# A change to a kernel

A Trainium2 kernel in raw Bass. Each change is traced through the code before it is run; then its result is given, and at the end why.

## The inputs

From the reference program:

~~~python
D_MODEL = 1024
BATCH = 1
SEQ = 512
DEPTH = 2
HEAD_DIM = 64
N_GROUPS = D_MODEL // HEAD_DIM
N_MEM_HEADS = 4
N_MIX_HEADS = N_GROUPS - N_MEM_HEADS
D_MIX = N_MIX_HEADS * HEAD_DIM
D_MEM = N_MEM_HEADS * HEAD_DIM
CHUNK = 128
Q_BLOCK = 128
N_MEM_TOKENS = 256
D_FF = 4 * D_MODEL
N_A_LAYERS = DEPTH - DEPTH // 2
N_B_LAYERS = DEPTH // 2
DN_ALPHA = (2 * DEPTH) ** 0.25
DN_BETA = (8 * DEPTH) ** -0.25
LN_EPS = 1e-5
kernel_name = "yoco_gmlp_fox_memory_hybrid"
_drawn_inputs = setup_inputs
def setup_inputs(seed: int = 0) -> dict:
    key = jax.random.key(seed)
    ks = jax.random.split(key, 20)
    f32 = jnp.float32
    d = D_MODEL
    nrm = lambda k, shp: jax.random.normal(k, shp, f32)
    x = nrm(ks[0], (BATCH, SEQ, d))
    mem = nrm(ks[1], (BATCH, N_MEM_TOKENS, d))
    a_w_in = nrm(ks[2], (N_A_LAYERS, d, 2 * D_MIX + D_MEM)) * d ** -0.5
    a_sgu_ln_g = 1.0 + 0.02 * nrm(ks[3], (N_A_LAYERS, D_MIX))
    a_sgu_ln_b = 0.02 * nrm(ks[4], (N_A_LAYERS, D_MIX))
    a_w_s = nrm(ks[5], (N_A_LAYERS, N_MIX_HEADS, CHUNK, CHUNK)) * (0.5 * CHUNK ** -0.5)
    a_b_s = 1.0 + 0.02 * nrm(ks[6], (N_A_LAYERS, N_MIX_HEADS, CHUNK))
    kv_wk = nrm(ks[7], (d, D_MIX)) * d ** -0.5
    kv_wv = nrm(ks[8], (d, D_MIX)) * d ** -0.5 * DN_BETA
    kv_wf = nrm(ks[9], (d, N_MIX_HEADS)) * d ** -0.5
    kv_w = jnp.concatenate([kv_wk, kv_wv, kv_wf], axis=-1)
    kv_b_f = jnp.linspace(1.0, 6.0, N_MIX_HEADS, dtype=f32) + 0.01 * nrm(ks[10], (N_MIX_HEADS,))
    b_w_q = nrm(ks[11], (N_B_LAYERS, d, D_MIX + D_MEM)) * d ** -0.5
    mk = nrm(ks[12], (DEPTH, d, D_MEM)) * d ** -0.5
    mv = nrm(ks[13], (DEPTH, d, D_MEM)) * d ** -0.5 * DN_BETA
    mem_w_kv = jnp.concatenate([mk, mv], axis=-1)
    w_o = nrm(ks[14], (DEPTH, D_MIX + D_MEM, d)) * (D_MIX + D_MEM) ** -0.5 * DN_BETA
    ln_g = 1.0 + 0.02 * nrm(ks[15], (DEPTH, 2, d))
    ln_b = 0.02 * nrm(ks[16], (DEPTH, 2, d))
    w_up = nrm(ks[17], (DEPTH, d, D_FF)) * d ** -0.5
    w_down = nrm(ks[18], (DEPTH, D_FF, d)) * D_FF ** -0.5 * DN_BETA
    return {"x": x, "mem": mem, "a_w_in": a_w_in, "a_sgu_ln_g": a_sgu_ln_g,
            "a_sgu_ln_b": a_sgu_ln_b, "a_w_s": a_w_s, "a_b_s": a_b_s,
            "kv_w": kv_w, "kv_b_f": kv_b_f, "b_w_q": b_w_q, "mem_w_kv": mem_w_kv,
            "w_o": w_o, "ln_g": ln_g, "ln_b": ln_b, "w_up": w_up, "w_down": w_down}
def setup_inputs(seed=0):
    import zlib
    import numpy as np
    out = dict(_drawn_inputs(seed))
    spreads = {}
    factors = {'mem': 4.469, 'a_sgu_ln_g': 28.711, 'a_sgu_ln_b': 29.714, 'a_b_s': 8.0, 'mem_w_kv': 3.627}
    for name, (base, spread) in spreads.items():
        noise = np.random.default_rng([zlib.crc32(name.encode()), seed]).standard_normal(out[name].shape)
        drawn = base * np.exp(spread * noise) if base else spread * noise
        out[name] = __import__('jax').numpy.asarray(drawn.astype(out[name].dtype))
    for name, factor in factors.items():
        out[name] = (out[name] * factor).astype(out[name].dtype)
    return out
~~~

## The kernel

This version passes the check below. Parts that the changes do not touch are left out, as marked.

~~~python
from contextlib import ExitStack
import concourse.bass as bass
from concourse import mybir
from concourse.alu_op_type import AluOpType as ALU
ACT = mybir.ActivationFunctionType
AX = mybir.AxisListType
F32 = mybir.dt.float32
F32R = mybir.dt.float32r
P = 128
HALF = P // 2
MASKED = -1.0e37
LN_EPS = 1e-5
class Pos:
    def __init__(self, base, trip=None, step=0):
        self.base, self.trip, self.step = base, trip, step
    def at(self, off=0, mul=1):
        n = self.base * mul + off
        return n if self.trip is None else self.trip * (self.step * mul) + n
    def half(self, off=0):
        n = (self.base + off) // 2
        return n if self.trip is None else self.trip * (self.step // 2) + n
    def plus(self, off):
        return Pos(self.base + off, self.trip, self.step)
    def times(self, mul, off=0):
        return Pos(self.base * mul + off, self.trip, self.step * mul)
    @property
    def slot(self):
        return self.base % 2
def wait(engine, semaphore, value):
    if not (isinstance(value, int) and value <= 0):
        engine.wait_ge(semaphore, value)
def trunk_kernel(nc, x, mem, a_w_in, a_sgu_ln_g, a_sgu_ln_b, a_w_s, a_b_s, kv_w, kv_b_f, b_w_q,
                 mem_w_kv, w_o, ln_g, ln_b, w_up, w_down, out):
    _, T, D = x.shape
    M = mem.shape[1]
    KT = D // P
    TT = T // P
    MT = M // P
    HEADS = a_w_s.shape[1]
    PAIRS = HEADS // 2
    DMIX = HEADS * HALF
    MEMPAIRS = (D - DMIX) // P
# ... lines 43 to 45 left out
    ALPHA = float(2 * w_up.shape[0]) ** 0.25
# ... lines 47 to 54 stand in the diff
    G_UP = [[32, 56], [116, 140]]
# ... lines 56 to 64 left out
    EARLY_UNITS = LEAD_UNITS + [22, 118, 26, 27, 28, 29, 30, 31, 92, 93, 94, 122, 123, 124, 125]
# ... lines 66 to 76 stand in the diff
        def psum(name):
            return ctx.enter_context(nc.psum_tensor(name, [P, 512], F32))
        def sem(name):
            return ctx.enter_context(nc.semaphore(name))
        base = [(nc.sbuf_base + 63) // 64 * 64]
        def put(name, shape, dtype, offset=None):
            size = 4
            for n in shape[1:]:
                size *= n
            if offset is None:
                offset = base[0]
                base[0] += (size + 63) // 64 * 64
            assert offset + size <= nc.sbuf_usable_end, (name, offset + size)
            return nc.alloc_sbuf_tensor_at(name, shape, dtype, offset=offset)
        K1 = 1024
        X0 = base[0]
        x_hi = put("x_hi", [P, KT, T], F32R)
        x_lo = put("x_lo", [P, KT, T], F32R)
# ... lines 95 to 102 left out
        ident = put("ident", [P, P], F32)
# ... lines 104 to 107 left out
        eps = put("eps", [P, 1], F32)
        par_raw = put("par_raw", [64, P], F32)
        par = put("par", [P, 64], F32)
# ... lines 111 to 113 left out
        sgu_stats = put("sgu_stats", [P, TT, PAIRS // 2, 6], F32)
        sgu_mv = put("sgu_mv", [P, TT, 2], F32)
        sgu_root = put("sgu_root", [P, TT], F32)
        sgu_rstd = put("sgu_rstd", [P, TT], F32)
        wf_raw = put("wf_raw", [P, KT, HEADS], F32)
        wf_hi = put("wf_hi", [P, KT, HEADS], F32R)
        wf_lo = put("wf_lo", [P, KT, HEADS], F32R)
        bf_row = put("bf_row", [P, HEADS], F32)
        v_tmp = put("v_tmp", [P, 2, T], F32)
        probs = put("probs", [P, 2, T], F32)
        top = base[0] + (128 - base[0]) % 512
        mix_hi = put("mix_hi", [P, KT, T], F32R, top)
        mix_lo = put("mix_lo", [P, KT, T], F32R, top + 16 * K1)
        qm = put("qm", [P, 2 * MEMPAIRS, T], F32R, top + 32 * K1)
        A0 = top + 40 * K1
        u_t = put("u_t", [P, PAIRS, T], F32, A0)
# ... lines 130 to 148 stand in the diff
        ks = put("ks", [P, 2, 2, T], F32R, A0 + 16 * K1)
        kc = put("kc", [P, 2, 2, T], F32R, A0 + 24 * K1)
        v_hi = put("v_hi", [P, 2, TT, P], F32R, A0 + 32 * K1)
        v_lo = put("v_lo", [P, 2, TT, P], F32R, A0 + 36 * K1)
# ... lines 153 to 208 left out
        tr = [psum("tr0"), psum("tr1")]
        pv = [psum("pv0"), psum("pv1")]
# ... lines 211 to 216 left out
        w_used = sem("w_used")
        part_done = sem("part_done")
        proj_free = [sem("proj_free0"), sem("proj_free1")]
        qk_hi = sem("qk_hi")
        fox_q_hi, fox_k_hi, k_copied = sem("fox_q_hi"), sem("fox_k_hi"), sem("k_copied")
        tr_done, tr_hi, tr_free = sem("tr_done"), sem("tr_hi"), sem("tr_free")
        x_hi_ready, x_ready = sem("x_hi_ready"), sem("x_ready")
        x_turned, x_out = sem("x_turned"), sem("x_out")
        mem_landed, x_landed = ([sem(f"{name}_landed{c}") for c in range(2)] for name in ("mem", "x"))
        mem2_landed, ws_landed = sem("mem2_landed"), sem("ws_landed")
        par_landed, sgu_landed, wf_landed = sem("par_landed"), sem("sgu_landed"), sem("wf_landed")
        const_ready, const_r, ws_masked = sem("const_ready"), sem("const_r"), sem("ws_masked")
        pool_step = sem("pool_step")
        bn_counted = sem("bn_counted")
        bn_step, zn_ready, zg_ready = sem("bn_step"), sem("zn_ready"), sem("zg_ready")
        bs_cleared, bs_hi, bs_ready = sem("bs_cleared"), sem("bs_hi"), sem("bs_ready")
        z_hi_ready, z_ready = sem("z_hi_ready"), sem("z_ready")
        sgu_done, sgu_gated = sem("sgu_done"), sem("sgu_gated")
# ... lines 235 to 237 left out
        pv_done, mix_hi_ready, mix_ready = sem("pv_done"), sem("mix_hi_ready"), sem("mix_ready")
# ... lines 239 to 245 left out
        shift_out, pre_shifted = sem("shift_out"), sem("pre_shifted")
# ... lines 247 to 253 stand in the diff
        y_done, y_stored = sem("y_done"), sem("y_stored")
# ... lines 255 to 331 left out
        def _(sp):
            def load(b, source):
                wait(sp, w_split, b.at(-1))
                sp.dma_start(w_raw[:, b.slot], source).then_inc(w_landed[b.slot], 16)
            def cols(w, c, r=0):
                return w[r:r + D, bass.ds(c, P)].rearrange("(k p) n -> p k n", p=P)
# ... lines 338 to 340 left out
            def feed_forward(layer):
                for half in range(2):
# ... lines 343 to 346 left out
                    if half and layer:
                        with sp.Fori(0, FT // 2) as i:
                            for c in range(2):
                                load(Pos(B_DN[layer][half] + c, i, 2),
                                     w_down[layer][bass.ds(i * (2 * P) + (FT + c) * P, P), :].rearrange("p (k n) -> p k n", n=P))
                        continue
                    with sp.Fori(0, KT) as i:
                        for c in range(2):
# ... lines 355 to 365 stand in the diff
            with sp.Fori(0, KT // 2) as i:
                for c in range(2):
                    load(Pos(B_WO[0] + c, i, 2), cols(w_o[0], i * (2 * P) + c * P))
# ... lines 369 to 383 left out
            for t in range(TT):
                for c in range(1 if t == TT - 1 else 2):
                    half = slice(c * D // 2, (c + 1) * D // 2)
                    sp.wait_ge(y_done, 2 * t + c + 1)
                    sp.dma_start(rows[:, t, half], y_nat[:, t, half]).then_inc(y_stored, 16)
            sp.wait_ge(y_stored, 32 * TT)
        @block.tensor
        def _(pe):
# ... lines 392 to 399 left out
            def project(b, g, hi, lo, columns=T, order=range(KT), ready=None, parts=(0, KT),
                        start=True, stop=True):
                bank = proj[g.slot]
                for n in range(*parts):
                    k = order[n]
                    if n == 0:
                        pe.wait_ge(w_split, b.at(1))
                        if start:
                            wait(pe, proj_free[g.slot], g.half())
                    if ready:
                        ready(n)
                    last = products(bank[:, 0:columns], block_terms(b, k, hi[:, k], lo[:, k]),
                                    start and n == 0, stop and n == KT - 1)
                if parts[1] == KT:
                    last.then_inc(w_used, 1)
# ... lines 415 to 435 left out
            def transposes(t, pieces):
                wait(pe, tr_free, t.at(-1))
                turned(tr[t.slot], pieces).then_inc(tr_done, 1)
# ... lines 439 to 450 left out
            def memory_values(layer):
                for c in range(2, 4):
                    g = Pos(G_MEM[layer][c])
                    pe.wait_ge(proj_free[g.slot], g.half(2))
                transposes(Pos(T_MV[layer]), [v_tmp[:, c, m * P:(m + 1) * P] for m in range(MT) for c in range(2)])
            def scores(s, u):
# ... lines 457 to 480 left out
                else:
                    own = step_kind(s).at(head, 2)
                    if u == 0 and s.base == STEP_A:
                        for q in range(MEMPAIRS):
                            pe.wait_ge(proj_free[q], (G_AQ + q) // 2 + 1)
# ... lines 486 to 491 left out
            def attend_pair(s, pair):
                pe.wait_ge(tr_free, tr_index(s, pair * TT + TT - 1).at(1))
                wait(pe, mix_ready, s.at(pair - 1, 2))
                ph, pl = double_places(pair)
                own = slice(pair * P, (pair + 1) * P)
                for head in range(2):
                    if pair == 0 and head == 1:
                        pe.wait_ge(f_step, 1)
                    for j in range(MT):
                        vh, vl = mv_hi[:, j, own], mv_lo[:, j, own]
# ... lines 502 to 511 stand in the diff
                if fox(s) and head == 0:
# ... lines 513 to 523 left out
            def turn_values(s, j):
                g = j.times(3, G_FOX + 2)
                pe.wait_ge(proj_free[g.slot], g.half(2))
                if double(s):
                    pe.wait_ge(exp_done, s.at(8, 8))
                else:
                    pe.wait_ge(mix_ready, s.at(1, 2))
                for t in range(TT):
# ... lines 532 to 538 stand in the diff
                        c = at[n] // KT
                        project(b.plus(c), g.plus(c), x_hi, x_lo, parts=(at[n] - c * KT, at[n + 1] - c * KT))
                    elif extra:
                        for part in extra.get(n, ()):
                            out_start(1, *part)
                for u in range(8):
                    filler(u)
                    if ahead(s):
                        scores(s, u)
                    if u >= 2:
# ... lines 549 to 554 stand in the diff
                turn(s, 7)
                if s.base == STEP_B:
                    cumulate()
                filler(9)
                attend(s, 1)
                if values is not None:
                    turn_values(s, values)
            def project_two(b, g, n, between=None):
                blocks = (b, g), (b.plus(1), g.plus(1))
                def high(c, k, h):
                    (u, q), own = blocks[c], tokens(h)
                    wh, wl = weights(u)
                    if k == 0 and h == 0:
                        pe.wait_ge(w_split, u.at(1))
                        wait(pe, proj_free[q.slot], q.half())
                    pe.wait_ge(x_hi_ready, KT * (2 * n + 1 + h) + k + 1)
                    products(proj[q.slot][:, own], [(wh[:, k], x_hi[:, k, own]), (wl[:, k], x_hi[:, k, own])], k == 0, False)
                def low(c, k, h):
                    (u, q), own = blocks[c], tokens(h)
                    pe.wait_ge(x_ready, KT * (2 * n + 1 + h) + k + 1)
                    last = products(proj[q.slot][:, own], [(weights(u)[0][:, k], x_lo[:, k, own])], False, k == KT - 1)
                    if k == KT - 1 and h:
                        last.then_inc(w_used, 1)
# ... lines 578 to 692 left out
            def feed_forward(layer):
                for half in range(2):
# ... lines 695 to 717 left out
                    def down(b, g, ready=False):
                        for c in range(2):
                            project(b.plus(c), g, h_hi[:, c * KT:(c + 1) * KT], h_lo[:, c * KT:(c + 1) * KT],
                                    ready=(lambda n: pe.wait_ge(h_ready, h0 + c * KT + n + 1)) if ready else None,
# ... lines 722 to 749 left out
            def spatial_gate():
                pe.wait_ge(exp_done, 16)
                pe.wait_ge(bs_ready, 1)
                for j in range(PAIRS):
                    both = slice(2 * j, 2 * j + 2)
                    for c in range(2):
                        wait(pe, sgu_gated, 2 * (j - 1) + c + 1)
                        twice = bs_rows[0:64, both].rearrange("p (a h) t -> p a (h t)", a=1).broadcast_to([64, 2, 2 * P])
                        products(sc[c][:, :].rearrange("p (a x) -> p a x", a=2), [(ones_r[0:64, :], twice)], stop=False)
# ... lines 759 to 765 stand in the diff
                    if j >= 2:
                        out_start(0, 1, j - 2)
            def forget_gate():
# ... lines 769 to 772 left out
                products(pv[1][0:HEADS, :], terms).then_inc(f_done, 1)
# ... lines 774 to 779 left out
            def cumulate():
# ... lines 781 to 783 left out
                pe.wait_ge(exp_done, 8 * STEP_B + 7)
# ... lines 785 to 792 left out
            for c in range(4):
                memory_projection(0, c)
                for k in range(4 * c, 4 * c + 4 if c < 2 else 0):
# ... lines 796 to 822 stand in the diff
            out_projection(0)
# ... lines 824 to 853 left out
        def _(act):
            def prepare(b):
                if b.trip is None and b.base >= B_DN[1][1] + 2 * KT:
                    return
                act.wait_ge(w_landed[b.slot], b.half(2) * 16)
                wait(act, w_used, space(b))
                act.copy(weights(b)[0], w_raw[:, b.slot]).then_inc(w_hi_ready, 1)
# ... lines 861 to 868 left out
            def turned_hi(t, target, source=None):
                act.wait_ge(tr_done, t.at(1))
                act.copy(target, tr[t.slot][:, :] if source is None else source).then_inc(tr_hi, 1)
# ... lines 872 to 879 left out
            def plain(b, g, target, function=ACT.Copy):
                act.wait_ge(w_used, b.at(1))
                act.activation(target, proj[g.slot][:, 0:target.shape[-1]], function).then_inc(proj_free[g.slot], 1)
# ... lines 883 to 892 left out
            def memory_queries(b, g, c):
                halves(b, g, [qm[own_rows(head), 2 * c + head, :] for head in range(2)], scale=SCALE)
            def memory_values(layer):
                turned_hi(Pos(T_MV[layer]), mv_hi[:, :, :], tr[T_MV[layer] % 2][:, :].rearrange("p (m c) -> p m c", m=MT))
# ... lines 897 to 914 left out
            def attended(s, head):
                rows = slice(head * HALF, (head + 1) * HALF)
                act.wait_ge(pv_done, s.at(head + 1, 2))
                if double(s):
                    for part in range(2):
                        last = act.copy(mix_hi[own_rows(part), PAIRS + head, :], pv[part][own_rows(part), :])
                    last.then_inc(mix_hi_ready, 1)
                    return
                act.copy(mix_hi[rows, bass.ds(step_tile(s), 1), :], pv[head][rows, :].rearrange("p (a t) -> p a t", a=1))\
# ... lines 924 to 932 stand in the diff
                act.activation((qs, ks)[c][rows, j, head, :], proj[g.slot][rows, :], ACT.Copy,
                               scale=(SCALE, 1.0)[c]).then_inc((fox_q_hi, fox_k_hi)[c], 1)
            def pair_step(s, b=None, g=None, values=None, late=None):
                mixing = b is not None and s.base < STEP_B
# ... lines 937 to 1090 left out
            for c in range(2):
                half = slice(c * D // 2, (c + 1) * D // 2)
                act.dma_start(mem_nat[:, :, half], mem[0].rearrange("(m p) d -> p m d", p=P)[:, :, half]).then_inc(mem_landed[c], 16)
# ... lines 1094 to 1102 stand in the diff
            def trunk_hi(tiles):
                for k in tiles:
                    act.wait_ge(x_out, k + 1)
                    act.copy(x_hi[:, k], x32[:, k]).then_inc(x_hi_ready, 1)
# ... lines 1107 to 1109 left out
            trunk_hi(range(4))
# ... lines 1111 to 1167 stand in the diff
                        act.copy(mix_hi[:, j - 1, c * 2 * P:(c + 1) * 2 * P], gated(j - 1, c)).then_inc(sgu_hi, 1)
            prepare(Pos(LEAD_UNITS[0]))
            act.wait_ge(sgu_ready, 2 * PAIRS)
# ... lines 1171 to 1186 left out
            act.copy(tri_r[:, :], tri_f[:, :]).then_inc(tri_set, 1)
# ... lines 1188 to 1216 left out
        def _(dve):
            def rest(target, whole, hi):
                return dve.tensor_tensor(target, whole, hi.bitcast(F32), ALU.subtract)
            def prepare(b):
                if b.trip is None and b.base >= B_DN[1][1] + 2 * KT:
                    return
                dve.wait_ge(w_hi_ready, b.at(1))
                hi, lo = weights(b)
                rest(lo, w_raw[:, b.slot], hi).then_inc(w_split, 1)
# ... lines 1226 to 1230 left out
            def turned_lo(t, h, target, hi, source=None):
                dve.wait_ge(tr_hi, h.at(1))
                rest(target, tr[t.slot][:, :] if source is None else source, hi).then_inc(tr_free, 1)
# ... lines 1234 to 1251 left out
            def memory_queries(g, q, c):
                halves(g, q, [qm[other_rows(head), 2 * c + head, :] for head in range(2)],
                       [qm[own_rows(head), 2 * c + head, :] for head in range(2)], SCALE)
            def memory_values(layer):
                turned_lo(Pos(T_MV[layer]), Pos(H_MV[layer]), mv_lo[:, :, :], mv_hi[:, :, :],
                          tr[T_MV[layer] % 2][:, :].rearrange("p (m c) -> p m c", m=MT))
# ... lines 1258 to 1290 left out
            def attended(s, head):
                rows = slice(head * HALF, (head + 1) * HALF)
                dve.wait_ge(mix_hi_ready, s.at(head + 1, 2))
                if double(s):
                    for part in range(2):
                        last = rest(mix_lo[own_rows(part), PAIRS + head, :], pv[part][own_rows(part), :], mix_hi[own_rows(part), PAIRS + head, :])
                    last.then_inc(mix_ready, 1)
                    return
# ... lines 1299 to 1314 stand in the diff
                    dve.wait_ge(sgu_landed, 64)
                dve.wait_ge(bn_step, n + 1)
                dve.scalar_tensor_tensor(out=z_nat[:, n], in0=z_nat[:, n], scalar=sgu_mv[:, n, 0:1], in1=g_all[:, :],
                                         op0=ALU.subtract, op1=ALU.mult).then_inc(zn_ready, 1)
            def gate_root():
                dve.wait_ge(bn_root, 1)
                dve.reciprocal(sgu_rstd[:, :], sgu_root[:, :]).then_inc(bn_step, 1)
            def gate_norm(n):
                dve.wait_ge(bn_step, TT + 1)
                dve.wait_ge(zn_ready, n + 1)
                dve.scalar_tensor_tensor(out=z_nat[:, n], in0=z_nat[:, n], scalar=sgu_rstd[:, n:n + 1], in1=b_all[:, :],
                                         op0=ALU.mult, op1=ALU.add).then_inc(zg_ready, 1)
            def fox_query(pair, g, head):
# ... lines 1328 to 1331 left out
                if head:
                    last.then_inc(proj_free[g.slot], 1)
# ... lines 1334 to 1346 left out
            def pair_step(s, b=None, g=None, values=None, late=None):
                mixing = b is not None and s.base < STEP_B
# ... lines 1349 to 1351 left out
                for u in range(8):
# ... lines 1353 to 1364 left out
                    if u >= 2:
# ... lines 1366 to 1373 stand in the diff
                        fox_key(values, g.plus(1), 0)
# ... lines 1375 to 1554 left out
            for k in range(KT):
# ... lines 1556 to 1559 left out
                elif k == 3:
                    prepare(Pos(2))
# ... lines 1562 to 1611 stand in the diff
                for c in range(2):
                    if j == PAIRS:
                        break
# ... lines 1615 to 1628 stand in the diff
                        dve.wait_ge(sgu_hi, 2 * (j - 1) + c + 1)
                        rest(mix_lo[:, j - 1, cols], gated(j - 1, c), mix_hi[:, j - 1, cols]).then_inc(sgu_ready, 1)
# ... lines 1631 to 1643 left out
            dve.tensor_copy(f_turned[0:HEADS, :], pv[1][0:HEADS, :]).then_inc(f_out, 1)
            memory_values(1)
            dve.wait_ge(f_done, 2)
            dve.tensor_tensor(f_log[:, :, :], pv[1][:, 0:TT * HEADS].rearrange("p (t h) -> p t h", t=TT),
                              bf_row[:, :].rearrange("p (a h) -> p a h", a=1).broadcast_to([P, TT, HEADS]), ALU.add).then_inc(f_step, 1)
# ... lines 1649 to 1690 left out
        def _(pool):
# ... lines 1692 to 1696 left out
            def trunk_lo(m, k, own=slice(0, T)):
# ... lines 1698 to 1700 left out
                pool.tensor_tensor(x_lo[:, k, own], x32[:, k, own], x_hi[:, k, own].bitcast(F32), ALU.subtract).then_inc(x_ready, 1)
# ... lines 1702 to 1707 left out
                               pattern=[[-1, P]], channel_multiplier=1).then_inc(const_ready, 1)
            for head in range(2):
                pool.wait_ge(const_ready, 2 + head)
# ... lines 1711 to 1716 stand in the diff
                               pattern=[[0, HEADS], [-1, P]], channel_multiplier=1).then_inc(ws_masked, 1)
            behind(pool.memset(head_rows[:, :], 0.0))
            for n, row in enumerate((64, 96, 1, 33)):
# ... lines 1720 to 1724 left out
            pool.wait_ge(wf_landed, 32)
            pool.tensor_copy(wf_hi[:, :, :], wf_raw[:, :, :]).then_inc(wf_hi_ready, 1)
            pool.wait_ge(wf_hi_ready, 1)
            pool.tensor_tensor(wf_lo[:, :, :], wf_raw[:, :, :], wf_hi[:, :, :].bitcast(F32), ALU.subtract).then_inc(wf_ready, 1)
            def tile_there(n, j, g):
                if j.base < 2 and j.trip is None:
                    pool.wait_ge(shifted, 2 * n + j.base + 1)
                else:
                    pool.wait_ge(proj_free[g.slot], g.half(2))
# ... lines 1734 to 1809 left out
~~~

## The check

Each version is built for the chip and then run in the instruction-level simulator with its race detector on. The run must end, and the outputs must be finite and agree with the reference within bounds. A version can fail by a data race, a semaphore race, a deadlock, NaN or inf, wrong values, a read of memory that it has not written, or a refusal by the build. The simulator fills memory that was never written with NaN and refuses most reads of bytes that still belong to an earlier tile.

## Change 1, to the kernel above

~~~diff
--- before.py
+++ after.py
@@ -47,8 +47,8 @@
     assert (T, D, M, HEADS, FF) == (512, 1024, 256, 12, 4096) and a_w_s.shape[2] == P
     B_MEM = [[0, 1, 2, 3], [26, 27, 92, 93]]
     G_MEM = [[0, 1, 2, 3], [30, 31, 82, 83]]
-    B_AV = G_AV = 4
-    B_AQ = G_AQ = 10
+    B_AQ = G_AQ = 4
+    B_AV = G_AV = 6
     B_AU = G_AU = 12
     B_WO, G_WO = [18, 114], [18, 104]
     B_UP = [[28, 60], [122, 154]]
@@ -66,11 +66,11 @@
     PART0, SQ0, ADD0 = [0, 4, 6], [0, 12, 22], [0, 9, 16]
     HT = T // 2
     STEP_A, STEP_B, STEP_FOX, STEP_LAST = 0, 2, 3, 8
-    T_MEM, T_MV, T_AV, T_PAR, T_WS = [0, 31], [4, 35], 5, 11, 12
-    T_STEP = [15, 20]
+    T_MEM, T_MV, T_PAR, T_WS = [0, 25], [4, 29], 21, 22
+    T_STEP = [5, 14]
     LATE = 4
-    H_MEM, H_MV, H_WS = [0, 24], [4, 28], 5
-    H_STEP = [8, 13]
+    H_MEM, H_MV, H_WS = [0, 24], [4, 28], 21
+    H_STEP = [5, 13]
     Q_MEM, Q_AQ, Q_BQ = [0, 4], 2, 6
     ctx = ExitStack()
     with ctx:
@@ -130,19 +130,19 @@
         z_nat = put("z_nat", [P, TT, DMIX], F32, A0 + 12 * K1)
         pa_hi = put("pa_hi", [P, 2, MT, T], F32R, A0 + 24 * K1)
         pa_lo = put("pa_lo", [P, 2, MT, T], F32R, A0 + 32 * K1)
-        z_hi = put("z_hi", [P, 2, TT, P], F32R, A0 + 40 * K1)
-        gate_even = put("gate_even", [P, 2, 2 * P], F32, A0 + 44 * K1)
-        ws_hi = put("ws_hi", [P, HEADS, P], F32R, A0 + 46 * K1)
-        ws_lo = put("ws_lo", [P, HEADS, P], F32R, A0 + 52 * K1)
-        bs_raw = put("bs_raw", [P, HEADS, P], F32, A0 + 6 * K1)
-        bs_rows = put("bs_rows", [P, HEADS, P], F32R, A0 + 58 * K1)
-        g_all = put("g_all", [P, DMIX], F32, A0 + 37 * K1)
-        b_all = put("b_all", [P, DMIX], F32, A0 + 64 * K1)
-        z_lo = put("z_lo", [P, 2, TT, P], F32R, A0 + 64 * K1)
+        z_hi = put("z_hi", [P, PAIRS, TT, P], F32R, A0 + 24 * K1)
+        z_lo = put("z_lo", [P, PAIRS, TT, P], F32R, A0 + 36 * K1)
+        ws_hi = put("ws_hi", [P, HEADS, P], F32R, A0 + 48 * K1)
+        ws_lo = put("ws_lo", [P, HEADS, P], F32R, A0 + 54 * K1)
+        bs_raw = put("bs_raw", [P, HEADS, P], F32, top)
+        bs_rows = put("bs_rows", [P, HEADS, P], F32R, A0 + 60 * K1)
+        gate_even = put("gate_even", [P, 2, 2 * P], F32, A0 + 66 * K1)
+        g_all = put("g_all", [P, DMIX], F32, top + 16 * K1)
+        b_all = put("b_all", [P, DMIX], F32, top + 19 * K1)
         memt_hi = put("memt_hi", [P, KT, M], F32R, top)
         memt_lo = put("memt_lo", [P, KT, M], F32R, top + 8 * K1)
         mem_nat = put("mem_nat", [P, MT, D], F32, top + 16 * K1)
-        ws_raw = put("ws_raw", [P, HEADS, P], F32, top + 24 * K1)
+        ws_raw = put("ws_raw", [P, HEADS, P], F32, top + 22 * K1)
         x_nat = put("x_nat", [P, TT, D], F32, top + 30 * K1)
         qs = put("qs", [P, 2, 2, T], F32R, A0)
         qc = put("qc", [P, 2, 2, T], F32R, A0 + 8 * K1)
@@ -247,7 +247,8 @@
         sq_ready, sum_added, sq_added = sem("sq_ready"), sem("sum_added"), sem("sq_added")
         stat_done, spread_done = sem("stat_done"), sem("spread_done")
         ln_step, ln_root = sem("ln_step"), sem("ln_root")
-        bn_root, u_ready = sem("bn_root"), sem("u_ready")
+        bn_root = sem("bn_root")
+        z_turned, z_out, z_gelu = sem("z_turned"), sem("z_out"), sem("z_gelu")
         fin_scaled, fin_moved, fin_ready = sem("fin_scaled"), sem("fin_moved"), sem("fin_ready")
         y_counted, y_step, y_rooted = sem("y_counted"), sem("y_step"), sem("y_rooted")
         row_done, y_centred = sem("row_done"), sem("y_centred")
@@ -355,11 +356,25 @@
                             load(Pos(B_DN[layer][half] + c, i, 2),
                                  cols(w_down[layer], i * P, (half * 2 + c) * D))
             memory_weights(0, range(4))
-            with sp.Fori(0, PAIRS // 2) as i:
-                for c in range(2):
-                    load(Pos(B_AV + c, i, 2), cols(a_w_in[0], i * (2 * P) + DMIX + c * P))
             for c in range(MEMPAIRS):
                 load(Pos(B_AQ + c), cols(a_w_in[0], 2 * DMIX + c * P))
+            for c in range(PAIRS):
+                load(Pos(B_AV + c), cols(a_w_in[0], DMIX + c * P))
+                if c == 0:
+                    sp.wait_ge(tr_done, T_MEM[0] + 4)
+                    sp.dma_start(ws_raw[:, :, :], a_w_s[0].rearrange("h t s -> t h s")).then_inc(ws_landed, 16)
+                elif c == 1:
+                    sp.dma_start(g_all[:, :], a_sgu_ln_g.broadcast_to([P, DMIX])).then_inc(sgu_landed, 16)
+                    sp.dma_start(b_all[:, :], a_sgu_ln_b.broadcast_to([P, DMIX])).then_inc(sgu_landed, 16)
+                elif c == 2:
+                    sp.wait_ge(bs_cleared, 1)
+                    for row in (0, 32):
+                        sp.dma_start(bs_raw[row:row + 1, :, :], a_b_s).then_inc(sgu_landed, 16)
+                    sp.dma_start(par_raw[0:32, :], ln_g.rearrange("l i (k p) -> (l i k) p", p=P)).then_inc(par_landed, 16)
+                    sp.dma_start(par_raw[32:64, :], ln_b.rearrange("l i (k p) -> (l i k) p", p=P)).then_inc(par_landed, 16)
+                elif c == 3:
+                    sp.dma_start(wf_raw[:, :, :], kv_w[:, 2 * DMIX:].rearrange("(k p) n -> p k n", p=P)).then_inc(wf_landed, 16)
+                    sp.dma_start(bf_row[:, :], kv_b_f.rearrange("(a n) -> a n", a=1).broadcast_to([P, HEADS])).then_inc(wf_landed, 16)
             with sp.Fori(0, PAIRS // 2) as i:
                 for c in range(2):
                     load(Pos(B_AU + c, i, 2), cols(a_w_in[0], i * (2 * P) + c * P))
@@ -502,10 +517,21 @@
                         last = products(pv[head][:, :], [(vh, ph[:, head, j, :]), (vh, pl[:, head, j, :]), (vl, ph[:, head, j, :])],
                                         j == 0, j == MT - 1)
                 last.then_inc(pv_done, 1)
+            def turn_z(n):
+                g = Pos(G_AV + n)
+                pe.wait_ge(proj_free[g.slot], g.half(2))
+                wait(pe, z_out, n - 1)
+                if n in (2, 3, 5):
+                    pe.wait_ge(mix_ready, n - 1)
+                for t in range(TT):
+                    last = pe.transpose(pv[n % 2][:, t * P:(t + 1) * P], v_tmp[:, g.slot, t * P:(t + 1) * P], ident[:, :])
+                last.then_inc(z_turned, 1)
             def attend(s, head):
                 if double(s):
                     attend_pair(s, head)
                     return
+                if s.trip is None and s.base < STEP_B:
+                    pe.wait_ge(z_out, (1, 2, 5, 4)[2 * s.base + head])
                 pe.wait_ge(tr_free, tr_index(s, head * TT + TT - 1).at(1))
                 wait(pe, mix_ready, s.at(head - 1, 2))
                 c = step_kind(s).slot
@@ -532,7 +558,8 @@
                     last = pe.transpose(values_bank(s)[:, t * P:(t + 1) * P], v_tmp[:, g.slot, t * P:(t + 1) * P], ident[:, :])
                 last.then_inc(vt_done, 1)
             def pair_step(s, b=None, g=None, values=None, extra=None):
-                at = [0, 5, 7] if s.base in (STEP_A, STEP_B) else [0, 3, 6]
+                mixing = b is not None and s.base < STEP_B
+                at = [0, 4, 6] if mixing else [0, 5, 7] if s.base == STEP_B else [0, 3, 6]
                 at += [8, 11, 14, 16, 18, 19, 21, 24]
                 def filler(n):
                     if b is not None:
@@ -549,6 +576,10 @@
                         turn(s, u - 2)
                     if not ahead(s):
                         scores(s, u)
+                    if mixing and u in (4, 7):
+                        turn_z(3 * s.base + u // 6)
+                    if mixing and s.base and u == 1:
+                        turn_z(2)
                 attend(s, 0)
                 turn(s, 6)
                 filler(8)
@@ -759,7 +790,7 @@
                         pe.wait_ge(z_ready, j + 1)
                         for n in range(2):
                             own = sc[c][:, n * 2 * P:(n + 1) * 2 * P]
-                            zh, zl = z_hi[:, j % 2, 2 * c + n], z_lo[:, j % 2, 2 * c + n]
+                            zh, zl = z_hi[:, j, 2 * c + n], z_lo[:, j, 2 * c + n]
                             last = products(own, [(zh, ws_hi[:, both]), (zh, ws_lo[:, both]), (zl, ws_hi[:, both])], start=False, stop=n == 1)
                         last.then_inc(sgu_done, 1)
                     out_start(0, 0, j)
@@ -796,27 +827,22 @@
                     pe.wait_ge(x_landed[c], 16)
                     wait(pe, x_out, k - 3)
                     turned(x_bank[k % 4], [x_nat[:, t, k * P:(k + 1) * P] for t in range(TT)]).then_inc(x_turned, 1)
-            def turn_v(t, g):
-                pe.wait_ge(proj_free[g.slot], g.half(2))
-                transposes(t, [v_tmp[:, g.slot, t * P:(t + 1) * P] for t in range(TT)])
-            project(Pos(B_AV), Pos(G_AV), x_hi, x_lo, ready=lambda k: pe.wait_ge(x_ready, k + 1))
+            project(Pos(B_AQ), Pos(G_AQ), x_hi, x_lo, ready=lambda k: pe.wait_ge(x_ready, k + 1))
             memory_values(0)
-            with pe.Fori(0, PAIRS // 2 - 1) as i:
-                for c in range(2):
-                    project(Pos(B_AV + 1 + c, i, 2), Pos(G_AV + 1 + c, i, 2), x_hi, x_lo)
-                    turn_v(Pos(T_AV + c, i, 2), Pos(G_AV + c, i, 2))
-            for c in range(PAIRS - 1, PAIRS + 1):
-                project(Pos(B_AV + c), Pos(G_AV + c), x_hi, x_lo)
-                turn_v(Pos(T_AV + c - 1), Pos(G_AV + c - 1))
+            project(Pos(B_AQ + 1), Pos(G_AQ + 1), x_hi, x_lo)
+            for s in range(2):
+                pair_step(Pos(STEP_A + s), Pos(B_AV + 3 * s), Pos(G_AV + 3 * s))
+            project(Pos(B_AU), Pos(G_AU), x_hi, x_lo, parts=(0, 3))
+            turn_z(PAIRS - 1)
+            project(Pos(B_AU), Pos(G_AU), x_hi, x_lo, parts=(3, KT))
+            project(Pos(B_AU + 1), Pos(G_AU + 1), x_hi, x_lo)
             pe.wait_ge(par_landed, 32)
             transposes(Pos(T_PAR), [par_raw[:, :]])
             pe.wait_ge(ws_masked, 1)
-            for n in range(4):
-                project(Pos(B_AQ + 1), Pos(G_AQ + 1), x_hi, x_lo, parts=(2 * n, 2 * n + 2))
-                if n < 3:
-                    transposes(Pos(T_WS + n), [ws_raw[:, h] for h in range(4 * n, 4 * n + 4)])
-            for s in range(2):
-                pair_step(Pos(STEP_A + s), Pos(B_AU + 3 * s), Pos(G_AU + 3 * s))
+            for n in range(3):
+                project(Pos(B_AU + 2 + n), Pos(G_AU + 2 + n), x_hi, x_lo)
+                transposes(Pos(T_WS + n), [ws_raw[:, h] for h in range(4 * n, 4 * n + 4)])
+            project(Pos(B_AU + 5), Pos(G_AU + 5), x_hi, x_lo)
             spatial_gate()
             for c, n in ((0, 6), (1, 4), (0, 7), (1, 5), (1, 6), (1, 7)):
                 out_start(0, c, n)
@@ -924,9 +950,8 @@
                     .then_inc(mix_hi_ready, 1)
             def step_projection(s, b, g, c):
                 if s.base < STEP_B:
-                    plain(b, g, u_t[:, g.base - G_AU, :])
-                else:
-                    plain(b, g, v_tmp[:, g.slot, :])
+                    wait(act, z_turned, g.base - G_AV - 1)
+                plain(b, g, v_tmp[:, g.slot, :])
             def fox_head(b, g, c, head):
                 j, rows = (g.base - G_FOX) // 3 % 2, own_rows(head)
                 act.wait_ge(w_used, b.at(1))
@@ -1094,9 +1119,6 @@
             for c in range(2):
                 half = slice(c * D // 2, (c + 1) * D // 2)
                 act.dma_start(x_nat[:, :, half], x[0].rearrange("(t p) d -> p t d", p=P)[:, :, half]).then_inc(x_landed[c], 16)
-            def gate_input(j):
-                g = j.plus(G_AV)
-                plain(j.plus(B_AV), g, v_tmp[:, g.slot, :], ACT.Gelu_apprx_tanh)
             prepare(Pos(0))
             for n in range(4):
                 memory_hi(0, n)
@@ -1111,57 +1133,41 @@
             prepare(Pos(3))
             memory_projection(0, 1)
             trunk_hi(range(4, 6))
-            prepare(Pos(B_AV))
-            act.dma_start(par_raw[0:32, :], ln_g.rearrange("l i (k p) -> (l i k) p", p=P)).then_inc(par_landed, 16)
-            act.dma_start(par_raw[32:64, :], ln_b.rearrange("l i (k p) -> (l i k) p", p=P)).then_inc(par_landed, 16)
+            prepare(Pos(B_AQ))
             trunk_hi(range(6, KT))
             memory_projection(0, 2)
-            prepare(Pos(B_AV + 1))
+            prepare(Pos(B_AQ + 1))
             memory_projection(0, 3)
             memory_values(0)
-            act.dma_start(ws_raw[:, :, :], a_w_s[0].rearrange("h t s -> t h s")).then_inc(ws_landed, 16)
-            act.wait_ge(bs_cleared, 1)
-            for row in (0, 32):
-                act.dma_start(bs_raw[row:row + 1, :, :], a_b_s).then_inc(sgu_landed, 16)
-            act.dma_start(wf_raw[:, :, :], kv_w[:, 2 * DMIX:].rearrange("(k p) n -> p k n", p=P)).then_inc(wf_landed, 16)
-            act.dma_start(bf_row[:, :], kv_b_f.rearrange("(a n) -> a n", a=1).broadcast_to([P, HEADS])).then_inc(wf_landed, 16)
-            gate_input(Pos(0))
-            act.dma_start(g_all[:, :], a_sgu_ln_g.broadcast_to([P, DMIX])).then_inc(sgu_landed, 16)
-            act.dma_start(b_all[:, :], a_sgu_ln_b.broadcast_to([P, DMIX])).then_inc(sgu_landed, 16)
-            with act.Fori(0, PAIRS // 2 - 1) as i:
-                for c in range(2):
-                    prepare(Pos(B_AV + c + 2, i, 2))
-                    gate_input(Pos(c + 1, i, 2))
-            act.wait_ge(sgu_landed, 64)
-            act.copy(bs_rows[0:64, :, :], bs_raw[0:64, :, :]).then_inc(bs_hi, 1)
-            prepare(Pos(B_AV + PAIRS))
-            gate_input(Pos(PAIRS - 1))
-            for c in range(MEMPAIRS):
-                prepare(Pos(B_AQ + c + 1))
-                if c == 1:
-                    for n in range(3):
-                        turned_hi(Pos(T_WS + n), ws_hi[:, 4 * n:4 * n + 4],
-                                  tr[(T_WS + n) % 2][:, :].rearrange("p (h t) -> p h t", h=4))
-                        if n == 1:
-                            act.wait_ge(bn_step, TT)
-                            act.activation(sgu_root[:, :], sgu_mv[:, :, 1], ACT.Sqrt, bias=eps[:, 0:1]).then_inc(bn_root, 1)
-                memory_queries(Pos(B_AQ + c), Pos(G_AQ + c), c)
-            pair_step(Pos(STEP_A), Pos(B_AU), Pos(G_AU))
-            act.wait_ge(zg_ready, TT)
-            for j in range(2):
-                act.copy(z_hi[:, j % 2], z_nat[:, :, j * P:(j + 1) * P]).then_inc(z_hi_ready, 1)
-            pair_step(Pos(STEP_A + 1), Pos(B_AU + 3), Pos(G_AU + 3))
+            memory_queries(Pos(B_AQ), Pos(G_AQ), 0)
+            prepare(Pos(B_AV))
+            memory_queries(Pos(B_AQ + 1), Pos(G_AQ + 1), 1)
+            for s in range(2):
+                pair_step(Pos(STEP_A + s), Pos(B_AV + 3 * s), Pos(G_AV + 3 * s))
+            prepare(Pos(B_AU + 1))
+            act.wait_ge(z_out, PAIRS)
+            for n in range(TT):
+                act.activation(z_nat[:, n], z_nat[:, n], ACT.Gelu_apprx_tanh).then_inc(z_gelu, 1)
+            for c in range(PAIRS):
+                if c < PAIRS - 1:
+                    prepare(Pos(B_AU + c + 2))
+                plain(Pos(B_AU + c), Pos(G_AU + c), u_t[:, c, :], ACT.Gelu_apprx_tanh)
+                if c == 0:
+                    act.wait_ge(bn_step, TT)
+                    act.activation(sgu_root[:, :], sgu_mv[:, :, 1], ACT.Sqrt, bias=eps[:, 0:1]).then_inc(bn_root, 1)
+                    act.wait_ge(sgu_landed, 64)
+                    act.copy(bs_rows[0:64, :, :], bs_raw[0:64, :, :]).then_inc(bs_hi, 1)
+                elif c < 3:
+                    act.wait_ge(zg_ready, TT)
+                    for j in range(3 * (c - 1), 3 * c):
+                        act.copy(z_hi[:, j], z_nat[:, :, j * P:(j + 1) * P]).then_inc(z_hi_ready, 1)
+                if 2 <= c < 5:
+                    n = c - 2
+                    turned_hi(Pos(T_WS + n), ws_hi[:, 4 * n:4 * n + 4],
+                              tr[(T_WS + n) % 2][:, :].rearrange("p (h t) -> p h t", h=4))
             for j in range(PAIRS + 1):
                 if j == 2:
                     prepare(Pos(B_WO[0] + 1))
-                if j < PAIRS:
-                    if j == 0:
-                        for g in (G_WO[0] - 2, G_WO[0] - 1):
-                            act.wait_ge(proj_free[g % 2], g // 2 + 1)
-                    act.activation(u_t[:, j, :], u_t[:, j, :], ACT.Gelu_apprx_tanh).then_inc(u_ready, 1)
-                if 0 < j < PAIRS - 1:
-                    act.wait_ge(sgu_done, 2 * j)
-                    act.copy(z_hi[:, (j + 1) % 2], z_nat[:, :, (j + 1) * P:(j + 2) * P]).then_inc(z_hi_ready, 1)
                 for c in range(2):
                     if j:
                         act.wait_ge(sgu_gated, 2 * (j - 1) + c + 1)
@@ -1299,16 +1305,14 @@
                 tile = bass.ds(step_tile(s), 1)
                 rest(mix_lo[rows, tile, :], pv[head][rows, :].rearrange("p (a t) -> p a t", a=1),
                      mix_hi[rows, tile, :]).then_inc(mix_ready, 1)
-            def gate_count(i):
-                dve.wait_ge(tr_free, Pos(0, i, 2).at(T_AV + 2) if i is not None else T_AV + PAIRS)
-                for n in range(TT):
-                    if i is None:
-                        dve.bn_stats(sgu_stats[:, n, PAIRS // 2 - 1], z_nat[:, n, DMIX - 2 * P:DMIX]).then_inc(bn_counted, 1)
-                    else:
-                        dve.bn_stats(sgu_stats[:, n, bass.ds(i, 1), :].rearrange("p a s -> p (a s)"),
-                                     z_nat[:, n, bass.ds(i * (2 * P), 2 * P)]).then_inc(bn_counted, 1)
+            def natural_z(n):
+                dve.wait_ge(z_turned, n + 1)
+                dve.tensor_copy(z_nat[:, :, n * P:(n + 1) * P], pv[n % 2][:, :].rearrange("p (t c) -> p t c", t=TT)).then_inc(z_out, 1)
             def gate_stats(n):
-                dve.wait_ge(bn_counted, TT * (PAIRS // 2))
+                dve.wait_ge(z_gelu, n + 1)
+                for part in range(PAIRS // 2):
+                    dve.bn_stats(sgu_stats[:, n, part], z_nat[:, n, part * 2 * P:(part + 1) * 2 * P]).then_inc(bn_counted, 1)
+                dve.wait_ge(bn_counted, (n + 1) * (PAIRS // 2))
                 dve.bn_aggr(sgu_mv[:, n], sgu_stats[:, n]).then_inc(bn_step, 1)
             def gate_scale(n):
                 if n == 0:
@@ -1366,8 +1370,10 @@
                         turned_probs(s, u - 2)
                     if not ahead(s):
                         normalize(s, u)
-                    if s.base == STEP_A and 1 <= u <= TT:
-                        gate_norm(u - 1)
+                    if mixing and u in (4, 7):
+                        natural_z(3 * s.base + u // 6)
+                    if mixing and s.base and u == 1:
+                        natural_z(2)
                     if reading and u in (2, 3):
                         fox_query(values, g, u - 2)
                     if reading and u == 6:
@@ -1562,50 +1568,48 @@
                 elif k == 5:
                     prepare(Pos(3))
                     memory_keys(0, 1)
+            prepare(Pos(B_AQ))
+            prepare(Pos(B_AQ + 1))
+            memory_values(0)
+            memory_queries(Pos(G_AQ), Pos(Q_AQ), 0)
             prepare(Pos(B_AV))
-            def natural_v(j):
-                dve.wait_ge(tr_done, j.at(T_AV + 1))
-                dve.tensor_copy(z_nat[:, :, bass.ds(j.at(0, P), P)],
-                                tr[(T_AV + j.base) % 2][:, :].rearrange("p (t c) -> p t c", t=TT)).then_inc(tr_free, 1)
-            prepare(Pos(B_AV + 1))
-            memory_values(0)
-            with dve.Fori(0, PAIRS // 2 - 1) as i:
-                for c in range(2):
-                    prepare(Pos(B_AV + c + 2, i, 2))
-                    natural_v(Pos(c, i, 2))
-                gate_count(i)
+            memory_queries(Pos(G_AQ + 1), Pos(Q_AQ + 1), 1)
+            for s in range(2):
+                pair_step(Pos(STEP_A + s), Pos(B_AV + 3 * s), Pos(G_AV + 3 * s))
+            def gate_lo(j):
+                dve.wait_ge(z_hi_ready, j + 1)
+                rest(z_lo[:, j], z_nat[:, :, j * P:(j + 1) * P], z_hi[:, j]).then_inc(z_ready, 1)
+            def spatial_lo(n):
+                four = slice(4 * n, 4 * n + 4)
+                turned_lo(Pos(T_WS + n), Pos(H_WS + n), ws_lo[:, four], ws_hi[:, four],
+                          tr[(T_WS + n) % 2][:, :].rearrange("p (h t) -> p h t", h=4))
+            prepare(Pos(B_AU + 1))
+            natural_z(PAIRS - 1)
+            for n in range(TT):
+                gate_stats(n)
+            prepare(Pos(B_AU + 2))
+            for n in range(TT):
+                gate_scale(n)
+            gate_root()
+            prepare(Pos(B_AU + 3))
+            for n in range(TT):
+                gate_norm(n)
+            dve.wait_ge(tr_done, T_PAR + 1)
+            dve.tensor_copy(par[:, :], tr[T_PAR % 2][:, 0:64]).then_inc(tr_free, 1)
             dve.wait_ge(bs_hi, 1)
             rest(bs_rows[32:64, :, :], bs_raw[32:64, :, :], bs_rows[32:64, :, :]).then_inc(bs_ready, 1)
-            prepare(Pos(B_AV + PAIRS))
-            natural_v(Pos(PAIRS - 2))
-            for c in range(MEMPAIRS):
-                prepare(Pos(B_AQ + c + 1))
-                if c == 1:
-                    for n in range(3):
-                        four = slice(4 * n, 4 * n + 4)
-                        turned_lo(Pos(T_WS + n), Pos(H_WS + n), ws_lo[:, four], ws_hi[:, four],
-                                  tr[(T_WS + n) % 2][:, :].rearrange("p (h t) -> p h t", h=4))
-                        if n:
-                            gate_scale(n - 1)
-                if c == 0:
-                    natural_v(Pos(PAIRS - 1))
-                    dve.wait_ge(tr_done, T_PAR + 1)
-                    dve.tensor_copy(par[:, :], tr[T_PAR % 2][:, 0:64]).then_inc(tr_free, 1)
-                memory_queries(Pos(G_AQ + c), Pos(Q_AQ + c), c)
-                if c == 0:
-                    gate_count(None)
-                    for n in range(TT):
-                        gate_stats(n)
-            gate_scale(2)
-            gate_scale(3)
-            gate_root()
-            def gate_lo(j):
-                dve.wait_ge(z_hi_ready, j + 1)
-                rest(z_lo[:, j % 2], z_nat[:, :, j * P:(j + 1) * P], z_hi[:, j % 2]).then_inc(z_ready, 1)
-            pair_step(Pos(STEP_A), Pos(B_AU), Pos(G_AU))
-            gate_lo(0)
-            gate_lo(1)
-            pair_step(Pos(STEP_A + 1), Pos(B_AU + 3), Pos(G_AU + 3))
+            for j in range(3):
+                gate_lo(j)
+            prepare(Pos(B_AU + 4))
+            for j in range(3, PAIRS):
+                gate_lo(j)
+            spatial_lo(0)
+            prepare(Pos(B_AU + 5))
+            spatial_lo(1)
+            prepare(Pos(B_WO[0]))
+            spatial_lo(2)
+            for g in (G_WO[0] - 2, G_WO[0] - 1):
+                dve.wait_ge(proj_free[g % 2], g // 2 + 1)
             for j in range(PAIRS + 1):
                 if j == 2:
                     prepare(Pos(B_WO[0] + 1))
@@ -1615,14 +1619,11 @@
                     dve.wait_ge(sgu_done, 2 * j + c + 1)
                     wait(dve, sgu_ready, 2 * (j - 2) + c + 1)
                     mixed = sc[c][:, :].rearrange("p (n h t) -> p n h t", n=2, h=2)
-                    dve.wait_ge(u_ready, j + 1)
                     for head in range(2):
                         rows = slice(head * HALF, (head + 1) * HALF)
                         last = dve.tensor_tensor(gated(j, c)[rows].rearrange("p (n t) -> p n t", n=2), mixed[rows, :, head],
                                                  u_t[rows, j, c * 2 * P:(c + 1) * 2 * P].rearrange("p (n t) -> p n t", n=2), ALU.mult)
                     last.then_inc(sgu_gated, 1)
-                if 0 < j < PAIRS - 1:
-                    gate_lo(j + 1)
                 for c in range(2):
                     if j:
                         cols = slice(c * 2 * P, (c + 1) * 2 * P)
@@ -1711,6 +1712,7 @@
                 pool.memset(mk_rest[other_rows(head), head:2 * MEMPAIRS:2, :].bitcast(F32), 0.0).then_inc(const_ready, 1)
             for k in range(KT):
                 trunk_lo(0, k)
+            pool.wait_ge(w_used, B_MEM[0][3] + 1)
             pool.memset(bs_raw[0:64, :, :], 0.0).then_inc(bs_cleared, 1)
             pool.wait_ge(ws_landed, 16)
             pool.affine_select(out=ws_raw[:, :, :], in_=ws_raw[:, :, :], compare_op=ALU.is_ge, fill=0.0, base=0,
~~~

### Trace

1. Hunks in order.
- Constants: the AQ units move to 4-5 and AV to 6-11. T_AV is dropped; T_STEP [5,14], T_MEM[1]=25, T_MV[1]=29, T_PAR=21, T_WS=22, H_STEP=[5,13], H_WS=21.
- SBUF map: z_hi/z_lo hold all PAIRS at A0+24K..48K, ws at 48..60K, bs_rows 60..66K, gate_even 66..70K; bs_raw at top, g_all, b_all and ws_raw at top+16K, 19K, 22K.
- Semaphores: u_ready goes; z_turned, z_out, z_gelu come.
- SP: the AV loop is unrolled with parameter DMAs between loads.
- PE: turn_z into pv[n%2], waits in attend, a new `at` table, reordered main line.
- ACT: step_projection to v_tmp; Gelu on z_nat after the steps; u_t written with Gelu.
- DVE: natural_z, gate_stats, reordered tail. Pool: one wait before the bs_raw memset.

2. Transposition counts on tr. T_MEM[0]=0..3, T_MV[0]=4, steps from T_STEP[0]=5. A step makes 8 `turn` calls, so steps A and A+1 use 16 turns, 5..20. T_PAR=21 and T_WS=22..24 follow, then T_MEM[1]=25 and T_MV[1]=29. Old order: 4, 5..10, 11, 12..14, 15..30, 31. The gap T_STEP[1]-T_STEP[0] is old 5, new 9. Old B steps start at 35+1=36 = 20+16; new 29+1=30 = 14+16. Closed: the table is consistent with STEP_B=2 at 8 turns each.

3. Hi counts. H_MEM[0]=0..3, H_MV=4, steps from 5, H_WS=21..23, H_MEM[1]=24. Sixteen step turns give 5..20, and T_PAR has no hi increment. Old: 5..7 ws, 8..23 steps, 24. H_STEP[1]=13: 13+16=29 = H_MV[1]+1. Closed.

4. Unit order. SP loads 0-3, 4-5 (AQ), 6-11 (AV), 12-17 (AU), 18.. (WO). ACT prepares 0-3, B_AQ, B_AQ+1, then B_AV=6 before query 1, then pair_step(B_AV) whose hidden body prepares ahead; afterwards `prepare(Pos(B_AU + 1))` =13. The old code called pair_step(B_AU) after `prepare(B_AQ + c + 1)` with c=1, that is B_AU=12, and after both steps 18 was prepared in the step and then B_WO[0]+1=19 came. By the same shift the steps prepare 7..12, next 13. ACT c=0..4 prepares 14..18; DVE prepares 13..17 and B_WO[0]=18. Both then do 19 at j==2. Closed.

5. proj bank counts. G numbers equal unit numbers here; slot is parity. PE waits proj_free g//2. Each of units 4,5 is a memory query; ACT and DVE halves together should give one increment, as the same helper did at 10,11 (even, odd). Q_AQ=2 is unchanged. Old memory_keys use slots 0..1 in Q, so order is preserved. Closed. `scores` waits proj_free[q] ≥ (G_AQ+q)//2+1 = 3: units 0,2,4 give 3. Closed.

6. SP loads against slots. load(b) waits w_split b-1, so unit 6 is loaded after split 5 and so on. SP at c==0 waits tr_done ≥ 4 after loading unit 6; tr_done 4 comes from the memory transposes, which precede everything. ws_raw at top+22K..28K overlaps mem_nat top+16K..24K, which those four transposes read; g_all and b_all at 16..22K also lie in mem_nat, issued after that wait. Does T_MEM[0]+4 cover all of mem_nat? M*D is MT×KT=16 blocks, four per transposition, hence 4. Closed. ws_raw's end 28K is below x_nat's 30K.

7. bs_raw at top..+6K overlaps memt_hi (top..8K). The last readers are memory projections, units 0..3; Pool waits `w_used ≥ B_MEM[0][3] + 1` = 4. w_used is PE's in-order increment per unit, so all memt_hi reads are over. mix_hi is also at top (top..16K, KT tiles of 2K). Who writes mix_hi tiles during steps A? Attended head-pairs go to step_tile(s) or, for memory heads, tiles PAIRS+..=6,7, at 12K..16K. bs_raw covers tiles 0..2, written only by the gate: mix_hi[:, j-1] from sgu after bs_rows is done. `bs_hi` and `bs_ready` read bs_raw before spatial_gate, since PE waits bs_ready before gating. g_all etc. lie in mix_lo (top+16K..32K): tiles 0..2 are g_all/b_all up to 22K, ws_raw 22..28K is tiles 3..5. Steps write tiles 6,7 at 28..32K. Closed against ws_raw's 28K end.

8. x_nat at top+30K..46K overlaps mix_lo tile 7 (30..32K), qm (32..40K) and u_t (A0..A0+6K). memory_queries writes qm at unit 4. PE finishes unit 4 after waiting x_ready for all k, and x_ready follows x_out, which follows the x transposes. Query 0 waits w_used 5. Closed. mk_rest's placement is left out.

9. z_nat at A0+12K..24K, first written by natural_z; pa_hi A0+24K..32K, pa_lo 32K..40K. z_hi and z_lo overlap pa. z_hi is written by ACT after `zg_ready ≥ 4`, which is after DVE finished gate_norm, after natural_z(5). Are the pa readers (PE attend) finished? natural_z(5) waits z_turned 6, and turn_z(5) is issued on PE after attend of step A+1; matmuls complete in program order, so z_turned 6 implies those reads ended. pa writers are DVE/ACT, earlier than PE's reads. z_lo by DVE likewise through z_hi_ready. Closed.

10. ws_hi at 48..54K, ws_lo 54..60K, bs_rows 60..66K, gate_even 66..70K. Old occupancy reached 68K (b_all 64..67K; z_lo 64..68K). New top end is A0+70K = top+110K against 68K for z_lo formerly. `put` asserts the end against nc.sbuf_usable_end. Later weights and buffers are in left-out lines 153-208, so the A region's extent past 68K cannot be formed; 2 KiB growth is all. gate_even inside an area also used by other buffers, such as w_raw or LEAD weights, cannot be seen.

11. Now pv banks: turn_z(n) uses pv[n%2], attend(s, head) uses pv[head]. PE order in step A (base 0): u=4 → turn_z(0), pv0; u=7 → turn_z(3*0+7//6=1), pv1; attend(0) waits z_out ≥ (1,2,5,4)[0]=1; attend(1) waits 2. Step A+1: u==1 → turn_z(2), pv0; u=4 → turn_z(3), pv1; u=7 → turn_z(4), pv0; attend(s,0) waits 5, attend(s,1) 4; then turn_z(5), pv1.
z_out ≥ n-1: turn_z(2) requires 1, frees pv0 of z0. turn_z(4) requires 3, frees z2. turn_z(5) requires 4. Closed.
mix_ready waits for n in (2,3,5): n-1 = 1, 2, 4. turn_z(2) needs pv0's attend of step A, mix_ready 1; turn_z(3) needs mix_ready 2; turn_z(5) needs head 1 of step A+1, mix_ready 4. turn_z(4) after z2 on pv0: no attend lies between. Closed.

12. Deadlock on DVE order: natural_z(2) at u==1 in step A+1, natural_z(3),(4) at u=4,7. mix_ready 1,2 come from DVE `attended` of step A. When does DVE call it? Its step end is hidden, but PE's turn_z(2) comes at u=1 of the next step, and old `attend` waited only `mix_ready s.at(head-1,2)`; attend(A,1) waits mix_ready 1. If attended(A,1) closes step A on DVE, it precedes natural_z(2). DVE at u waits nothing later than PE's u. `turned_probs(u-2)` precedes natural_z on DVE as `turn` precedes turn_z on PE. Consistent.

13. turn_z(n) needs proj_free of unit 6+n. pair_step fillers: `at=[0,4,6,8,11,...]`, at[n] in eighths of units from b. filler(u) before turn_z at u=4: at[5]=14 ≥ 8, so unit 0 (ends at 8, filler(2)) is done. turn_z(1) at u=7: filler(7) runs at[7]..at[8] = 18..19... list: index 0:0, 1:4, 2:6, 3:8, 4:11, 5:14, 6:16, 7:18, 8:19, 9:21, 10:24. Unit 1 ends at index 6 =16, filler(5). Unit 2 starts at filler(6). Unit 2 completes with filler(9); turn_z(2) at u=1 next step, after filler(0),(1). Does that filler's project wait on a proj_free circularly? Unit 9 (slot 1) waits proj_free[1] ≥ 4 = unit 7 freed by ACT's plain. Fine.

14. v_tmp reuse: plain writes v_tmp[:, g.slot] after `wait(act, z_turned, g.base - G_AV - 1)`. Unit 6+n waits z_turned n-1, i.e. turn_z(n-2) complete, which read that slot. ACT for n=2 needs z_turned 1; n=3 needs 2; n=4 needs 3 (turn_z(2)); n=5 needs 4. g.slot: 6→0, 7→1; turn_z uses the same g.slot. v_tmp earlier reader is memory_values(0): T_MV at c=2,3 in tr 4, read by PE before. For n=0,1 `wait` receives -1, 0 and is skipped. Write of v_tmp slot 0 by plain follows w_used 7, after PE's memory_values transposes. Closed.

15. ACT's position: plain(n=2), unit 8, in step A's end: z_turned 1 came at u=4. Unit 11 finishes in filler(9) of step A+1, needs z_turned 4 from u=4. Closed.

16. After the steps: PE projects B_AU parts (0,3), turn_z(5), parts (3,8). project at n==0 waits w_split 13 (unit 12) and proj_free[0] ≥ 6: units 0,2,4,6,8,10. Good. turn_z(5) waits proj_free[1] ≥ 11//2+1: half(2) = (11+2)//2=6, units 1,3,5,7,9,11. Good. It also waits mix_ready 4 and z_out 4; DVE `attended` of A+1 ends step. Good.

17. ACT: `prepare(B_AU+1)`, z_out 6, Gelu on z_nat four times in place, z_gelu. DVE natural_z(5) after prepare 13. DVE gate_stats: z_gelu n+1, bn_stats x3, bn_counted (n+1)*3, bn_aggr → bn_step. gate_scale waits bn_step n+1; sgu_landed 64: increments are g, b, two bs rows = 64. gate_root waits bn_root; ACT's Sqrt after plain(AU 0) waits bn_step 4. But ACT's prepare(B_AU+2)=14 precedes; w_raw needs SP load, which needs split 13, done by DVE before stats. plain(12) needs w_used 13. DVE prepares 14 before gate_scale, needs ACT prepare 14 at c=0, whose `space(b)` wait is hidden. Fine. ACT c=1: prepare 15, plain(13), then zg_ready 4; DVE after gate_root prepares 15, then gate_norm. Good. bn_step TT+1 for gate_norm: 4+1. Good.

18. bs_hi: ACT copies bs_rows rows 0..63; DVE `rest` in 32:64 afterwards. PE T_PAR: par_landed 32, tr_free ≥ 20. DVE copies par at tr_done 22. PE then projects 14, T_WS 22, whose tr[0] needs `tr_free t-1` = 21, step turn 20. T_WS+1=23 on tr[1] needs 22 frees, i.e. par, which DVE performs before gate_lo. T_WS+2=24 needs tr_free 23: spatial_lo(0). DVE before spatial_lo(0): gate_lo 0..5 and prepare 16. ACT: c=2: prepare 16, plain(14), z_hi 3..5, turned_hi(0); c=3: prepare 17, plain(15), turned_hi(1); c=4: prepare 18, plain(16), turned_hi(2).
Does plain(16) wait behind turn 24? PE: project 14, T22, 15, T23, 16, T24, 17. project 16 needs split 17 (unit 16) and proj_free from plain(14). T24 needs tr_free 23 from spatial_lo(0), which needs tr_hi after c=2. Project 17 needs unit 17 split: DVE after spatial_lo(0), ACT prepare at c=3. Unit 18 split before spatial_lo(2). No cycle.

19. u_t at A0..A0+12K is written by plain with Gelu; it overlaps x_nat, dead. target.shape[-1]=T, a legal PSUM read by ACT. u_ready is replaced by DVE's `proj_free[g%2] ≥ g//2+1` for g=16,17: 9 each, counting units 0..16 and 1..17. The reader waits on the writer's completion. Closed.

20. PE spatial_gate clears sc banks: it waits exp_done 16, bs_ready 1, z_ready j+1. Its ws_hi/ws_lo reads need spatial_lo(2): no tr_free wait stands in the gate. Formerly project/turn order gave tr_free through `turn`'s waits in the following steps (pair_step turned on both tr slots); now T_WS+2 is the last turn before spatial_gate. Do any PE waits in the printed gate imply tr_free 25? z_ready comes before spatial_lo on DVE: gate_lo(0..5) all precede spatial_lo(0). out_start needs split 18, issued by DVE before spatial_lo(2), and only after j's products.

21. Follow it: for j=0 both=0:2, ws_lo of heads 0..3 from spatial_lo(0). T24 needed tr_free 23, so spatial_lo(0) is complete on PE's view; j=0,1 are safe. project(17) waits split 18 = unit 17, before spatial_lo(1). j=2,3 read heads 4..7 (spatial_lo(1)); j=4,5 read heads 8..11 (spatial_lo(2)).
`wait(pe, sgu_gated, 2*(j-1)+c+1)`: for j=1, sgu_gated ≥ 1. DVE increments sgu_gated only in the loop after spatial_lo(2) in its program, and ACT's hi likewise. So j≥1 on PE follows DVE's sgu_gated, after spatial_lo(1) and (2). DVE is strict FIFO, and its completion at the later gated instruction follows the earlier ones. j=0 is covered by tr_free 23. The suspicion closes, for ws_lo and, through tr_hi, ws_hi.

22. Is sc free for j=0? It was last read for exp in step A+1; exp_done 16 covers both steps. out_start(0,0,j) uses banks left out; pv/tr use there is unseen. gate_even written by DVE at j, after b_all/pa death.

23. ws_masked: Pool masks ws_raw after ws_landed; Pool's memset now waits w_used 4, SP waits bs_cleared after loading unit 8 (c==2). No wait in Pool depends on SP past that. Unit 8 loads when split 7 is done; w_used 4 precedes. Closed. par_raw DMAs have no readers earlier.

24. Weighing: counts, banks and aliases meet on every printed line. The riskiest access is PE's ws read in spatial_gate without a fresh tr_free wait, closed by `wait(pe, sgu_gated, ...)` and the tr_free wait inside transposes(T_WS+2). Left-out preparation lines inside pair_step and buffers past A0+68K remain the residual risk. The forecast is a pass.

Verdict before the run: it passes the check (chance of passing: 68 in 100).

### Result

The version passed the check. It also gave the right result on a Trainium2 chip.

## Why change 1 passed

A near version failed with a data race:

~~~text
RaceCondition: Single-core race (core 0)
WRITE(u_t_83) without proper synchronization with prior op READ(bs_raw_91) which is DVE instruction #140, but this WRITE is only synchronized with DVE instructions through #138.
Prior Instruction I-7599 : DVE TensorTensor wait:S[bs_hi]>=1 out=[dt.float32r@bs_rows_92_set+49152:[[1536, 32], [1, 1536]]] in=[dt.float32@bs_raw_91_set+49152:[[1536, 32], [1, 1536]], dt.float32@bs_rows_92_set+49152:[[1536, 32], [1, 1536]]] op=AluOpType.subtract  update:S[bs_ready]++1
[cut]
~~~

From that version to this one:

~~~diff
--- before.py
+++ after.py
@@ -135,5 +135,5 @@
         ws_hi = put("ws_hi", [P, HEADS, P], F32R, A0 + 48 * K1)
         ws_lo = put("ws_lo", [P, HEADS, P], F32R, A0 + 54 * K1)
-        bs_raw = put("bs_raw", [P, HEADS, P], F32, A0 + 6 * K1)
+        bs_raw = put("bs_raw", [P, HEADS, P], F32, top)
         bs_rows = put("bs_rows", [P, HEADS, P], F32R, A0 + 60 * K1)
         gate_even = put("gate_even", [P, 2, 2 * P], F32, A0 + 66 * K1)
@@ -1711,7 +1711,8 @@
                 pool.wait_ge(const_ready, 2 + head)
                 pool.memset(mk_rest[other_rows(head), head:2 * MEMPAIRS:2, :].bitcast(F32), 0.0).then_inc(const_ready, 1)
-            pool.memset(bs_raw[0:64, :, :], 0.0).then_inc(bs_cleared, 1)
             for k in range(KT):
                 trunk_lo(0, k)
+            pool.wait_ge(w_used, B_MEM[0][3] + 1)
+            pool.memset(bs_raw[0:64, :, :], 0.0).then_inc(bs_cleared, 1)
             pool.wait_ge(ws_landed, 16)
             pool.affine_select(out=ws_raw[:, :, :], in_=ws_raw[:, :, :], compare_op=ALU.is_ge, fill=0.0, base=0,
~~~

`bs_raw` could most easily have broken this version. It fills 6 KiB, and DVE reads it in `rest(bs_rows[32:64, :, :], bs_raw[32:64, :, :], ...)`, now late, after `gate_norm`.

The near version left it at `A0 + 6 * K1`, under `u_t[:, 3]` to `u_t[:, 5]`. The message names that pair: a write of `u_t`, which in the printed code is ACT's `plain`, against DVE read #140. It fits c=3 (likely, since the write is cut). Unit 15 needs only the split from `prepare(Pos(B_AU + 3))`, and ACT's other link is `zg_ready` at TT. Both precede that `rest`, and the `par` copy sits between, matching #138 against #140. For c=4 the split of unit 16 follows the `rest`.

In the earlier kernel the same overlap held, because DVE ran the `rest` before splitting any `B_AU` unit.

At `top` the next writer is ACT's copy into `mix_hi[:, j - 1]`, which waits `sgu_gated`, incremented by DVE after the `rest`. The earlier tenant there is `memt_hi`; `pool.wait_ge(w_used, B_MEM[0][3] + 1)` holds the memset until its last projection, unit 3, has completed. The deciding rule comes from the code and the message: a reused range whose last reader is on another engine needs a wait that reaches that reader.

The trace in hindsight. The forecast was right. Step 7 decided it: `bs_raw` is checked against `memt_hi` through `w_used` 4, and against `mix_hi` through the gate.

Step 10 is false, as is its copy in step 1: "gate_even 66..70K". `[P, 2, 2 * P]` F32 is 2 × 256 × 4 = 2048 bytes, so it ends at `A0 + 68 * K1`, where the old `z_lo` ended. The "2 KiB growth" is 0.

Step 12 is false in "attend(A,1) waits mix_ready 1": `s.at(head - 1, 2)` is 0 there, so `wait` skips it, and the first wait for 1 is the one in `turn_z(2)`. Step 23 is false in "No wait in Pool depends on SP past that": `pool.wait_ge(wf_landed, 32)` needs the DMAs that SP issues at `c == 3`, but it stands after the memset, so no cycle forms.

Step 12 also rested on a guess, "If attended(A,1) closes step A"; steps 4, 5, 17 and 22 also leaned on left-out lines. The pass settles for the simulator the unseen step order and the overlap with unseen buffers; the correct chip run shows no harm in that run.

To carry over. When a reorder moves a buffer's last read later, list every buffer aliasing its bytes and check that each next writer is held by a wait or an explicit drain until that read has completed. After moving the buffer, repeat the check for the previous tenant's last reader at the new place.
